# A change to a kernel

A Trainium2 kernel in Tile. Each change is traced through the code before it is run; then its result is given, and at the end why.

## The inputs

From the reference program:

~~~python
D_MODEL = 1024
BATCH = 1
SEQ = 512
DEPTH = 1
CHUNK = 64
Q_BLOCK = 128
PLE_DIM = 256
D_MIX = D_MODEL
D_ATTN = D_MIX // 2
D_CONV = D_MIX - D_ATTN
N_HEADS_A = 4
HEAD_DIM_V = D_ATTN // N_HEADS_A
HEAD_DIM_QK = HEAD_DIM_V // 2
CONV_WIDTH = 3
N_IN_PARTS = 8
D_IN = 4 * D_ATTN + 4 * D_CONV
EPS = 1e-6
SUBLN_EPS = 1e-5
DEPTH_2 = 2
N_MIXERS = 2
FOURIER_GROUPS = 4
FOURIER_GROUP_DIM = D_MODEL // FOURIER_GROUPS
RET_HEADS = 4
RET_QK_DIM = D_MODEL // RET_HEADS
RET_V_DIM = 2 * RET_QK_DIM
RET_CHUNK = 128
ROPE_BASE = 10000.0
D_FF = -(-8 * D_MODEL // (3 * 256)) * 256
_drawn_inputs = setup_inputs
def setup_inputs(seed=0):
    out = dict(first_inputs(seed))
    for name, value in second_inputs(seed + 1).items():
        if name != "x":
            out[name + "_2"] = value
    return out
def setup_inputs(seed=0):
    import zlib
    import numpy as np
    out = dict(_drawn_inputs(seed))
    spreads = {}
    factors = {'lambda_k1': 4.164,
     'lambda_q2': 4.39,
     'subln_gain': 6.354,
     'post_norm_gain': 4.275,
     'ple_norm_gain': 7.597,
     'b_ada_2': 5.312,
     'norm_mix_g_2': 44.333,
     'norm_ffn_g_2': 8.0,
     'final_norm_g_2': 8.049,
     'b_ada_final_2': 4.289}
    for name, (base, spread) in spreads.items():
        noise = np.random.default_rng([zlib.crc32(name.encode()), seed]).standard_normal(out[name].shape)
        drawn = base * np.exp(spread * noise) if base else spread * noise
        out[name] = __import__('jax').numpy.asarray(drawn.astype(out[name].dtype))
    for name, factor in factors.items():
        out[name] = (out[name] * factor).astype(out[name].dtype)
    return out
~~~

## The kernel

This version passes the check below. Parts that the changes do not touch are left out, as marked.

~~~python
import math
import numpy as np
import concourse.bacc as bacc
import concourse.bass as bass
import concourse.tile as tile
from concourse import mybir
from concourse.bass_utils import run_bass_kernel_spmd
F32 = mybir.dt.float32
R = mybir.dt.float32r
BF = mybir.dt.bfloat16
AF = mybir.ActivationFunctionType
ALU = mybir.AluOpType
AXX = mybir.AxisListType.X
D = 1024
T = 512
KD = 8
FT = 22
NEG = -3.0e38
VEC_SIZES = [
    ("pre", 8), ("post", 8), ("pleg", 8), ("subln", 1), ("conv", 12), ("bada", 112),
    ("nmix", 16), ("nffn", 16), ("nfin", 8), ("mask", 1), ("nmask", 1),
]
VEC = {}
# ... lines 24 to 27 left out
NVEC = _o
N_ADA = 112
N_CHUNK = 2 + 32 + 8 + 8 + 3 + 8 + 44 + 22 + 48 + 16 + 44 + 22
FOUR_FIRST = 2 + 32 + 8 + 8 + 3
FOUR = range(FOUR_FIRST, FOUR_FIRST + 8)
class Prog:
    def __init__(self, nc, tc, io, pools):
        self.nc, self.tc, self.io = nc, tc, io
        self.sb, self.tp, self.sp, self.cp, self.pp = pools
        self.n = 0
        self.plan = []
        self.pos = 0
        self.raw = {}
        self.wt = {}
        self.n_dma = 0
        self.n_prep = 0
        self.ahead = 4
        self.cur = -1
        self.hold = False
        self.raw_ahead = 3
        self.ada_dma = 0
        self.ada_done = 0
        self.ada_raw = {}
        self.ada_credit = 0.0
        self.ada_rate = 0.0
        self.ada_limit = N_ADA
    def name(self, s):
        self.n += 1
        return f"{s}{self.n}"
    def big(self, shape=(128, 2, 512), dt=F32, name="b"):
        return self.sb.tile(list(shape), dt, tag="b", name=self.name(name))
    def tmp(self, shape=(128, 512), dt=F32, name="t"):
        return self.tp.tile(list(shape), dt, tag="t", name=self.name(name))
    def small(self, w, name="s"):
        return self.sp.tile([128, w], F32, tag="s", name=self.name(name))
    def const(self, shape, name, dt=F32):
        return self.cp.tile(list(shape), dt, tag=name, name=name)
    def bank(self, name="ps"):
        return self.pp.tile([128, 512], F32, tag="ps", name=self.name(name))
    def dma_to(self, upto):
        nc = self.nc
        while self.n_dma < min(upto, N_CHUNK):
            t = self.big((128, 1024), F32, "raw")
            nc.sync.dma_start(t, self.io["ws"][self.n_dma])
            self.raw[self.n_dma] = t
            self.n_dma += 1
    def prep(self):
        nc = self.nc
        c = self.n_prep
        self.dma_to(c + 1)
        raw = self.raw.pop(c)
        if c in FOUR:
            comb = self.big((128, 4, 2, 128), F32, "comb")
            rv = raw.rearrange("p (g a c) -> p g a c", g=4, a=2)
            nc.vector.scalar_tensor_tensor(
                comb[:, :, 0, :], rv[:, :, 1, :], self.vec("mask", 0), rv[:, :, 0, :], ALU.mult, ALU.add)
            nc.vector.scalar_tensor_tensor(
                comb[:, :, 1, :], rv[:, :, 0, :], self.vec("nmask", 0), rv[:, :, 1, :], ALU.mult, ALU.add)
            raw = comb.rearrange("p g a c -> p (g a c)")
        H = self.big((128, 1024), R, "wh")
        L = self.big((128, 1024), R, "wl")
        nc.scalar.copy(H, raw)
        nc.vector.tensor_tensor(L, raw, H.bitcast(F32), op=ALU.subtract)
        self.wt[c] = (H, L)
        self.n_prep += 1
        self.dma_to(c + 1 + self.raw_ahead)
    def touch(self, c):
        self.cur = c
        while self.n_prep <= c:
            self.prep()
        self.wt.pop(c - 6, None)
        if not self.hold:
            self.tick()
    def tick(self):
        if self.n_prep < min(self.cur + 1 + self.ahead, N_CHUNK):
            self.prep()
        self.ada_credit += self.ada_rate
        while self.ada_credit >= 1.0:
            self.ada_credit -= 1.0
            self.ada_step()
    def block(self, key, width=1):
        c, b = divmod(self.pos, 8)
        assert b + width <= 8
        if b == 0:
            self.touch(c)
        for i in range(width):
            self.plan.append(key + (i,) if width > 1 else key)
        self.pos += width
        H, L = self.wt[c]
        s = slice(b * 128, (b + width) * 128)
        return H[:, s], L[:, s]
    def pad_chunk(self):
        while self.pos % 8:
            self.plan.append(None)
            self.pos += 1
    def ada_load(self, upto):
        while self.ada_dma < min(upto, N_ADA):
            t = self.big((128, 1024), F32, "ada")
            self.nc.sync.dma_start(t, self.io["wada"][self.ada_dma])
            self.ada_raw[self.ada_dma] = t
            self.ada_dma += 1
    def ada_step(self):
        n = self.ada_done
        if n >= self.ada_limit:
            return
        self.ada_load(n + 1)
        junk = self.tmp((128, 1024), BF, "junk")
        self.nc.vector.tensor_tensor_reduce(
            out=junk, in0=self.ada_raw.pop(n), in1=self.cact, scale=1.0, scalar=0.0,
            op0=ALU.mult, op1=ALU.add, accum_out=self.mod[:, n:n + 1])
        self.ada_done += 1
        self.ada_load(min(n + 3, self.ada_limit))
    def ada_need(self, upto):
        while self.ada_done < upto:
            self.ada_step()
    def mod_bias(self, a, b):
        self.ada_need(b)
        self.nc.vector.tensor_tensor(self.mod[:, a:b], self.mod[:, a:b], self.vecs[:, VEC["bada"] + a:VEC["bada"] + b], op=ALU.add)
    def mod_gain(self, name, sc, gain):
        g = self.const((128, 8), name)
        self.nc.vector.scalar_tensor_tensor(g, self.mod[:, sc:sc + 8], 1.0, gain, ALU.add, ALU.mult)
        return g
    def vec(self, name, i):
        o = VEC[name] + i
        return self.vecs[:, o:o + 1]
    def mm3(self, ps, w, r, first, last):
        te = self.nc.tensor
        te.matmul(ps, w[0], r[0], start=first, stop=False)
        te.matmul(ps, w[0], r[1], start=False, stop=False)
        te.matmul(ps, w[1], r[0], start=False, stop=last)
    def split(self, H, L, src, scale=None):
        nc = self.nc
        if scale is None:
            nc.scalar.copy(H, src)
            nc.vector.tensor_tensor(L, src, H.bitcast(F32), op=ALU.subtract)
        else:
            nc.scalar.mul(H, src, scale)
            nc.vector.scalar_tensor_tensor(L, src, scale, H.bitcast(F32), ALU.mult, ALU.subtract)
    def hl(self, t, sl=slice(None)):
        return t[:, 0, sl], t[:, 1, sl]
    def rstd(self, out, parts, dim, eps):
# ... lines 169 to 171 left out
        ps = self.bank("st")
# ... lines 173 to 178 left out
        nc.scalar.activation(out, pv, AF.Sqrt, bias=eps, scale=1.0 / dim)
        nc.vector.reciprocal(out, out)
    def gemm_group(self, name, ms, ks, rhs, nk=None):
        ps = {m: self.bank() for m in ms}
        nk = len(ks)
        for i, k in enumerate(ks):
            for m in ms:
                w = self.block((name, k, m))
                self.mm3(ps[m], w, rhs(k), i == 0, i == nk - 1)
        return ps
    def gemm_tile(self, name, m, ks, rhs):
        ps = self.bank()
        nk = len(ks)
        for i, k in enumerate(ks):
            w = self.block((name, k, m))
            self.mm3(ps, w, rhs(k), i == 0, i == nk - 1)
        return ps
class Norm:
    def __init__(self, p, x, gain, shift, eps, view=None):
        self.p, self.x, self.gain, self.shift, self.eps = p, x, gain, shift, eps
        self.view = view or (lambda ap, hf: ap if hf is None else ap[:, hf * 256:(hf + 1) * 256])
        self.acc = p.tmp(name="acc")
        self.rs = None
        self.cnt = {}
        self.last = {}
    def add(self, k, hf=None):
        p, nc = self.p, self.p.nc
        c = self.cnt.get(hf, 0)
        self.cnt[hf] = c + 1
        src = self.view(self.x(k), hf)
        acc = self.view(self.acc, hf)
        if c == 0:
            nc.scalar.square(acc, src)
            return
        sq = p.tmp(name="sq")
        dst = self.view(sq, hf)
        nc.scalar.square(dst, src)
        if c == KD - 1:
            self.last[hf] = dst
        else:
            nc.vector.tensor_tensor(acc, acc, dst, op=ALU.add)
    def stat(self, hf=None):
        p = self.p
        if self.rs is None:
            self.rs = p.tmp(name="rstd")
        out = self.view(self.rs, hf)
        p.rstd(out, [self.view(self.acc, hf), self.last[hf]], D, self.eps)
    def normed(self, k, hf=None):
        p, nc = self.p, self.p.nc
        t = p.tmp(name="nt")
        tv = self.view(t, hf)
        nc.vector.scalar_tensor_tensor(
            tv, self.view(self.x(k), hf), self.gain[:, k:k + 1], self.view(self.rs, hf), ALU.mult, ALU.mult)
        return tv
    def make(self, h, k, hf=None):
        p, nc = self.p, self.p.nc
        tv = self.normed(k, hf)
        H, L = self.view(h[k][:, 0, :], hf), self.view(h[k][:, 1, :], hf)
        if self.shift is None:
            p.split(H, L, tv)
        else:
            sh = self.shift[:, k:k + 1]
            nc.scalar.activation(H, tv, AF.Identity, bias=sh, scale=1.0)
            nc.vector.scalar_tensor_tensor(L, tv, sh, H.bitcast(F32), ALU.add, ALU.subtract)
def emit(nc, tc, io):
    with (
        tc.tile_pool(name="big", bufs=43) as sb,
        tc.tile_pool(name="tmp", bufs=11) as tp,
        tc.tile_pool(name="small", bufs=16) as sp,
        tc.tile_pool(name="const", bufs=1) as cp,
        tc.tile_pool(name="psum", bufs=8, space=bass.MemoryType.PSUM) as pp,
        tc.manual_schedule(),
    ):
        p = Prog(nc, tc, io, (sb, tp, sp, cp, pp))
        body(p)
        assert p.pos == N_CHUNK * 8, (p.pos, N_CHUNK * 8)
        assert p.ada_done == N_ADA
        return p.plan
def body(p):
    nc, io = p.nc, p.io
    V, S, TE = nc.vector, nc.scalar, nc.tensor
    pT = p.big(name="pT")
    nc.sync.dma_start(pT, io["pT"])
    p.dma_to(1)
    p.vecs = p.const((128, NVEC), "vecs")
    nc.sync.dma_start(p.vecs, io["vecs"])
    xp = []
    for i in range(4):
        t = p.big(name="x")
        nc.sync.dma_start(t, io["xT"][:, 2 * i:2 * i + 2, :])
        xp.append(t)
        if i == 1:
            p.dma_to(2)
    x0 = lambda k: xp[k // 2][:, k % 2, :]
    craw = p.big((128, 1024), F32, "craw")
    nc.sync.dma_start(craw, io["crep"])
    misc = p.const((128, 256 + 256), "misc")
    nc.sync.dma_start(misc, io["misc"])
    ident = misc[:, 0:128]
    p.dma_to(2 + p.raw_ahead)
    p.ones = p.const((128, 128), "ones")
    V.memset(p.ones, 1.0)
    eps6 = p.const((128, 1), "eps6")
    V.memset(eps6, 1e-6)
    eps5 = p.const((128, 1), "eps5")
    V.memset(eps5, 1e-5)
    p.mod = p.const((128, N_ADA), "mod")
    KS = list(range(KD))
    ph = [p.big(dt=R, name="ph") for _ in range(2)]
    p.split(*p.hl(ph[0]), pT[:, 0, :])
    p.prep()
    p.split(*p.hl(ph[1]), pT[:, 1, :])
    p.hold = True
    nrm = Norm(p, x0, p.vecs[:, VEC["pre"]:VEC["pre"] + 8], None, eps6)
    ev = [p.big(name="e") for _ in range(4)]
    e = lambda k: ev[k // 2][:, k % 2, :]
    ple = Norm(p, e, p.vecs[:, VEC["pleg"]:VEC["pleg"] + 8], None, eps6)
    h = [p.big(dt=R, name="h") for _ in range(KD)]
    for m in range(8):
        ps = p.gemm_tile("w_ple_proj", m, [0, 1], lambda k: p.hl(ph[k]))
        V.tensor_copy(e(m), ps)
        ple.add(m)
        if m == 0:
            p.prep()
        nrm.add(m)
    nrm.stat()
    p.prep()
    for k in range(KD):
        nrm.make(h, k)
        if k % 2:
            p.prep()
    ple.stat()
    for k in range(KD):
        V.scalar_tensor_tensor(e(k), e(k), ple.gain[:, k:k + 1], ple.rs, ALU.mult, ALU.mult)
    p.hold = False
    hr = lambda k: p.hl(h[k])
    p.cact = p.const((128, 1024), "cact")
    S.activation(p.cact, craw, AF.Silu)
    p.ada_rate = 0.85
    p.ada_load(2)
    lm = misc[:, 256:512].rearrange("p (a b) -> p a b", a=4)
    lprod = p.tmp((128, 128), name="lp")
    V.tensor_tensor(lprod.rearrange("p (a b) -> p a b", a=2), lm[:, 0:2, :], lm[:, 2:4, :], op=ALU.mult)
    lsum = p.small(2, "ls")
    V.tensor_reduce(lsum, lprod.rearrange("p (a b) -> p a b", a=2), axis=AXX, op=ALU.add)
    lam = p.const((128, 2), "lam")
    S.activation(lsum, lsum, AF.Exp)
    V.memset(lam[:, 0:1], 1.0)
    V.scalar_tensor_tensor(lam[:, 1:2], lsum[:, 1:2], -0.2, lsum[:, 0:1], ALU.add, ALU.subtract)
    sg08 = p.const((128, 1), "sg08")
    V.tensor_scalar_mul(sg08, p.vec("subln", 0), 0.8)
    QK = {}
    def qk_evac(name, hd, ps):
        t = p.big(dt=R, name=name)
        H, L = p.hl(t)
        p.split(H, L, ps, 0.125 if name == "q" else None)
        QK[name, hd] = t
    W_Q, W_K, W_V, W_ZA, W_B, W_C, W_U, W_ZC = (4 * i for i in range(8))
    ps = p.gemm_group("w_in", [W_Q, W_K, W_Q + 1, W_K + 1], KS, hr)
    qk_evac("q", 0, ps[W_Q])
    qk_evac("k", 0, ps[W_K])
    qk_evac("q", 1, ps[W_Q + 1])
    qk_evac("k", 1, ps[W_K + 1])
    strips = [p.big(name="strip") for _ in range(2)]
    for i in range(2):
        nc.sync.dma_start(strips[i], io["strip"][:, 2 * i:2 * i + 2, :])
    def vproj(name, m0, center, between):
        ps = [p.bank("v") for _ in range(4)]
        for k in range(KD):
            w = p.block((name, k, m0), 4)
            for s in range(4):
                p.mm3(ps[s], p.hl(h[k], slice(s * 128, s * 128 + 128)), w, k == 0, k == KD - 1)
            if between:
                between(k)
        out = []
        for s in range(4):
            t = p.big(dt=R, name="v")
            H, L = p.hl(t)
            if center:
                c = p.tmp(name="vc")
                sm = p.small(1, "vs")
                S.activation(c, ps[s], AF.Copy, accum_out=sm)
                S.mul(sm, sm, -1.0 / 512.0)
                S.activation(H, ps[s], AF.Identity, bias=sm, scale=1.0)
# ... lines 363 to 392 left out
        V.tensor_tensor(sm, sm, lam, op=ALU.mult)
# ... lines 394 to 401 left out
        ps = p.bank("tr")
# ... lines 403 to 406 left out
        src = ps[:, 0:128 * lo].rearrange("p (j c) -> p j c", j=lo)
        cs = slice(128 * i, 128 * i + 128)
# ... lines 409 to 416 left out
        ps = p.bank("pv")
# ... lines 418 to 436 left out
    first = merged + [[("c", 0), ("c", 1)]]
    second = [
        [("a", 2, 0), ("a", 2, 1)], [("a", 2, 2), ("b", 2, 0), ("b", 2, 1)], [("a", 2, 3), ("b", 2, 2)],
        [("a", 3, 0), ("a", 3, 1), ("b", 2, 3)], [("a", 3, 2), ("b", 3, 0), ("b", 3, 1), ("c", 2)],
        [("a", 3, 3), ("b", 3, 2)], [("b", 3, 3)], [("c", 3)],
    ]
    def run_units(us):
        for u in us:
            {"a": att_a, "b": att_b, "c": att_c}[u[0]](*u[1:])
# ... lines 446 to 454 left out
        ps = p.gemm_tile("w_in", base + j, KS, hr)
# ... lines 456 to 504 left out
    for hd in range(4):
        t = p.tmp(name="an")
        V.scalar_tensor_tensor(t, at(hd), sg08, held["rs", hd], ALU.mult, ALU.mult)
        V.tensor_tensor(t, t, held["za", hd // 2][:, hd % 2, :], op=ALU.mult)
        mixed[hd] = p.big(dt=R, name="mix")
        p.split(*p.hl(mixed[hd]), t)
    mr = lambda k: p.hl(mixed[k])
    mx = [p.big(name="mx") for _ in range(4)]
    mxv = lambda k: mx[k // 2][:, k % 2, :]
    post = Norm(p, mxv, p.vecs[:, VEC["post"]:VEC["post"] + 8], None, eps6)
    KO = [4, 5, 6, 7, 0, 1, 2, 3]
    ps = p.gemm_group("w_out", [0, 1, 2, 3], KO, mr)
    for m in range(4):
        V.tensor_copy(mxv(m), ps[m])
        for hf in range(2):
            post.add(m, hf)
    xh = [p.big(dt=R, name="xh") for _ in range(KD)]
    def mix_evac(m, hf, ps):
        V.tensor_copy(post.view(mxv(m), hf), ps)
    def make_x(k, hf):
        t = post.normed(k, hf)
        xv = post.view(x(k), hf)
        V.tensor_tensor(xv, xv, t, op=ALU.add)
        p.split(post.view(xh[k][:, 0, :], hf), post.view(xh[k][:, 1, :], hf), xv)
    xr = lambda k: p.hl(xh[k])
    dummy = p.const((128, 1), "dummy")
    def tail(name, ms, ks, rhs, evac, norm, make):
        blocks = {}
        p.hold = True
        def half(m, hf):
            ps = p.bank("tl")
            for i, k in enumerate(ks):
                if hf == 0:
                    blocks[k, m] = p.block((name, k, m))
                r = rhs(k)
                p.mm3(ps[:, :256], blocks[k, m], (norm.view(r[0], hf), norm.view(r[1], hf)), i == 0, i == len(ks) - 1)
            return ps[:, :256]
        n = len(ms)
        for i, m in enumerate(ms):
            evac(m, 0, half(m, 0))
            norm.add(m, 0)
            if i != n - 1:
                p.tick()
        per = [0] + [KD * (i + 1) // (n - 1) - KD * i // (n - 1) for i in range(n - 1)]
        k0 = 0
        for i, m in enumerate(ms):
            ps = half(m, 1)
            if i == 0:
                S.activation(dummy, eps6, AF.Sqrt)
            if i == 1:
                norm.stat(0)
            evac(m, 1, ps)
            norm.add(m, 1)
            for k in range(k0, k0 + per[i]):
                make(k, 0)
            k0 += per[i]
        p.hold = False
    def head(name, ms, h, norm, make):
        ps = {m: p.bank("hd") for m in ms}
        blocks = {}
        p.hold = True
        for k in range(KD):
            for m in ms:
                blocks[k, m] = p.block((name, k, m))
                p.mm3(ps[m][:, 0:256], blocks[k, m], p.hl(h[k], slice(0, 256)), k == 0, k == KD - 1)
            if k == 1:
                norm.stat(1)
            if k >= 3:
                make(k - 3, 1)
        for k in range(KD - 3, KD):
            make(k, 1)
        for k in range(KD):
            for m in ms:
                p.mm3(ps[m][:, 256:512], blocks[k, m], p.hl(h[k], slice(256, 512)), k == 0, k == KD - 1)
            if k % 2:
                p.tick()
        p.hold = False
        return ps
    tail("w_out", [4, 5, 6, 7], KO, mr, mix_evac, post, make_x)
    def gate_evac(m, hf, ps, view):
        t = p.tmp(name="gt")
        tv = view(t, hf)
        S.activation(tv, ps, AF.Sigmoid)
        V.tensor_tensor(tv, tv, view(e(m), hf), op=ALU.mult)
        xv = view(x(m), hf)
        V.tensor_tensor(xv, xv, tv, op=ALU.add)
    p.mod_bias(0, 16)
    G = p.mod_gain("G0", 8, p.vecs[:, VEC["nmix"]:VEC["nmix"] + 8])
    def inter(ap, hf):
        if hf is None:
            return ap
        return ap.rearrange("p (a b c) -> p b a c", a=2, b=2)[:, hf]
    n0 = Norm(p, x, G, p.mod[:, 0:8], eps6, view=inter)
    ps = head("w_ple_gate", [0, 1, 2, 3], xh, post, make_x)
    for m in range(4):
        gate_evac(m, None, ps[m], lambda ap, hf: ap)
        for hf in range(2):
            n0.add(m, hf)
    hpm = [p.big((128, 2, 2, 256), R, "hpm") for _ in range(KD)]
    def make_pm(k, hf):
        t = n0.normed(k, hf)
        sh = n0.shift[:, k:k + 1]
        t2 = p.tmp((128, 2, 2, 128), F32, "t2")
        S.activation(t2[:, 0], t, AF.Identity, bias=sh, scale=1.0)
        cs = slice(128 * hf, 128 * hf + 128)
        V.tensor_tensor(t2[:, 1, 0], t2[:, 0, 0], t2[:, 0, 1], op=ALU.add)
        V.tensor_tensor(t2[:, 1, 1], t2[:, 0, 0], t2[:, 0, 1], op=ALU.subtract)
        p.split(hpm[k][:, 0, :, cs], hpm[k][:, 1, :, cs], t2[:, 1])
    def gate_tail(m, hf, ps):
        gate_evac(m, hf, ps.rearrange("p (a c) -> p a c", a=2), inter)
    tail("w_ple_gate", [4, 5, 6, 7], KS, xr, gate_tail, n0, make_pm)
    tf = [p.block(("dft", j, 0), 2) for j in range(2)]
    UH = {}
    UL = {}
    def stage1(s):
        for pm in range(2):
            UH[pm, s] = p.big((128, 2, 4, 128), R, "UH")
            UL[pm, s] = p.big((128, 2, 4, 128), R, "UL")
        for gq in range(2):
            for pm in range(2):
                ps = p.bank("f1")
                for gi in range(2):
                    g = gq * 2 + gi
                    for j in range(2):
                        t = hpm[2 * g + j]
                        w = (t[:, 0, pm, 128 * s:128 * s + 128], t[:, 1, pm, 128 * s:128 * s + 128])
                        p.mm3(ps[:, 256 * gi:256 * gi + 256], w, tf[j], j == 0, j == 1)
                src = ps.rearrange("p (g a c) -> p a g c", g=2, a=2)
                p.split(UH[pm, s][:, :, 2 * gq:2 * gq + 2, :], UL[pm, s][:, :, 2 * gq:2 * gq + 2, :], src)
    stage1(0)
    n0.stat(1)
    for k in range(KD):
        make_pm(k, 1)
        if k in (3, 7):
            p.tick()
    stage1(1)
    tt = {}
    for eo in range(2):
        for cs in range(2):
            for s in range(2):
                tt[eo, cs, s] = p.block(("dftt", 4 * eo + 2 * cs + s, 0), 2)
    p.pad_chunk()
    f = [p.big(dt=R, name="f") for _ in range(8)]
    fps = p.bank("f128")
    for eo in range(2):
        for s in range(2):
            w = tuple(u[eo, s].rearrange("p a g c -> p (a g c)")[:, 512:1024].rearrange("p (m q) -> p m q", q=4)[:, :, 0]
                      for u in (UH, UL))
            p.mm3(fps[:, 256 * eo:256 * eo + 256], w, tt[eo, 0, s], s == 0, s == 1)
    f128 = p.tmp(name="f128")
    for g in range(4):
        for ab in range(2):
            ps = p.bank("f2")
            for eo in range(2):
                for s in range(2):
                    w = (UH[eo, s][:, ab, g, :], UL[eo, s][:, ab, g, :])
                    p.mm3(ps[:, 256 * eo:256 * eo + 256], w, tt[eo, ab, s], s == 0, s == 1)
            t = f[2 * g + ab]
            ov = lambda i, t=t: t[:, i, :].rearrange("p (t e) -> p e t", e=2)
            p.split(ov(0), ov(1), ps.rearrange("p (e t) -> p e t", e=2))
            if ab == 1:
                src = fps[32 * g:32 * g + 1].rearrange("p (e t) -> p e t", e=2)
                p.split(ov(0)[0:1], ov(1)[0:1], src)
            else:
                p.tick()
    fr = lambda k: p.hl(f[k])
    p.mod_bias(16, 48)
    def res_evac(gcol):
        def ev_(m, hf, ps):
            xv = x(m) if hf is None else x(m)[:, hf * 256:(hf + 1) * 256]
            V.scalar_tensor_tensor(xv, ps, p.mod[:, gcol + m:gcol + m + 1], xv, ALU.mult, ALU.add)
        return ev_
    class Four:
        pass
    def four_group(ms):
        ps = {m: p.bank() for m in ms}
        bl = {}
        for m in ms:
            for k in range(KD):
                bl[k, m] = p.block(("four", k, m))
        for k in range(KD):
            for m in ms:
                p.mm3(ps[m], bl[k, m], fr(k), k == 0, k == KD - 1)
        return ps
    nf = []
    G1 = p.mod_gain("G1", 32, p.vecs[:, VEC["nffn"]:VEC["nffn"] + 8])
    n1 = Norm(p, x, G1, p.mod[:, 24:32], eps6)
    ev1 = res_evac(16)
    for ms in ((0, 1), (2, 3)):
        ps = four_group(ms)
        for m in ms:
            ev1(m, None, ps[m])
            for hf in range(2):
                n1.add(m, hf)
    def layer_tail(name, ms, ks, rhs, ev_, norm):
        hh = [p.big(dt=R, name="h") for _ in range(KD)]
        make = lambda k, hf: norm.make(hh, k, hf)
        tail(name, ms, ks, rhs, ev_, norm, make)
        return hh, make
    def ffn(layer, h, norm, make, gcol, next_norm):
        name_in, name_out = f"ffn_in{layer}", f"ffn_out{layer}"
        hrr = lambda k: p.hl(h[k])
        hid = {}
        def pair_evac(m, pg, pu):
            t = p.tmp(name="sg")
            S.activation(t, pg, AF.Silu)
            V.tensor_tensor(t, pu, t, op=ALU.mult)
            hid[m] = p.big(dt=R, name="hid")
            p.split(*p.hl(hid[m]), t)
        ps = head(name_in, [0, FT, 1, FT + 1], h, norm, make)
        pair_evac(0, ps[0], ps[FT])
        pair_evac(1, ps[1], ps[FT + 1])
        ev_ = res_evac(gcol)
        hdr = lambda k: p.hl(hid[k])
        nh = FT // 2
        for half in range(2):
            for m in range(half * nh, half * nh + nh):
                if m in hid:
                    continue
                pg = p.gemm_tile(name_in, m, KS, hrr)
                pu = p.gemm_tile(name_in, FT + m, KS, hrr)
                pair_evac(m, pg, pu)
            ks = list(range(half * nh, half * nh + nh))
            if half == 1:
                nn = next_norm()
            ps = p.gemm_group(name_out, [0, 1, 2, 3], ks, hdr)
            for m in range(4):
                ev_(m, None, ps[m])
                if half == 1:
                    for hf in range(2):
                        nn.add(m, hf)
            if half == 0:
                for m in range(4, 8):
                    ev_(m, None, p.gemm_tile(name_out, m, ks, hdr))
            else:
                return nn, ks, hdr, ev_, name_out
    hh, make = layer_tail("four", [4, 5, 6, 7], KS, fr, ev1, n1)
    def norm2():
        p.mod_bias(48, 64)
        G2 = p.mod_gain("G2", 56, p.vecs[:, VEC["nmix"] + 8:VEC["nmix"] + 16])
        return Norm(p, x, G2, p.mod[:, 48:56], eps6)
    n2, ks, hdr, ev_, nm = ffn(0, hh, n1, make, 40, norm2)
    hh, make2 = layer_tail(nm, [4, 5, 6, 7], ks, hdr, ev_, n2)
# ... lines 748 to 757 left out
    for hd in range(4):
# ... lines 759 to 785 left out
        def scores(j):
            ps = p.bank("rs")
            for d in range(2):
                p.mm3(ps, p.hl(kk[d], slice(128 * j, 128 * j + 128)), p.hl(q[d]), d == 0, d == 1)
            t = p.tmp(name="sd")
            V.tensor_tensor(t, ps, strip[:, 384 - 128 * j:896 - 128 * j], op=ALU.mult)
            o = p.big(dt=R, name="sd")
            p.split(*p.hl(o), t)
            sd.append(o)
        def between(k):
            if k in (4, 5, 6, 7):
                scores(k - 4)
        vv = vproj("ret_in", 16 + 4 * hd, True, between)
        sgt = [p.big(name="sgt") for _ in range(2)]
        def gtile(d):
            ps = p.gemm_tile("ret_in", 32 + 4 * hd + d, KS, hrr)
            S.activation(sgt[d // 2][:, d % 2, :], ps, AF.Silu)
# ... lines 803 to 821 left out
        rs = p.tmp(name="rrs")
# ... lines 823 to 834 left out
        if hd % 2 == 1:
            ks = list(range(4 * hd - 4, 4 * hd + 4))
            orr = lambda k: p.hl(outs[k])
            ps = p.gemm_group("ret_out", [0, 1, 2, 3], ks, orr)
            for m in range(4):
                evr(m, None, ps[m])
                if hd == 3:
                    for hf in range(2):
                        n3.add(m, hf)
            if hd == 1:
                for m in range(4, 8):
                    evr(m, None, p.gemm_tile("ret_out", m, ks, orr))
                for k in ks:
                    outs.pop(k)
    hh, make3 = layer_tail("ret_out", [4, 5, 6, 7], ks, orr, evr, n3)
    def norm4():
        p.mod_bias(96, 112)
        G4 = p.mod_gain("G4", 104, p.vecs[:, VEC["nfin"]:VEC["nfin"] + 8])
        return Norm(p, x, G4, p.mod[:, 96:104], eps6)
    n4, ks, hdr, ev_, nm = ffn(1, hh, n3, make3, 88, norm4)
    ot = {}
    def make_out(k, hf):
        t = n4.normed(k, hf)
        if k % 2 == 0:
            ot[hf] = p.tmp((128, 2, 256), F32, "o")
        S.activation(ot[hf][:, k % 2, :], t, AF.Identity, bias=n4.shift[:, k:k + 1], scale=1.0)
        if k % 2 == 1:
            nc.sync.dma_start(io["out"][:, k - 1:k + 1, 256 * hf:256 * hf + 256], ot[hf])
    tail(nm, [4, 5, 6, 7], ks, hdr, ev_, n4, make_out)
    n4.stat(1)
    for k in range(KD):
        make_out(k, 1)
def const_tables():
    f64 = np.float64
    pidx = np.arange(128)[:, None]
    c = np.arange(512)[None, :]
    strip = np.empty((128, 4, 512), np.float32)
    slopes = np.exp2(-8.0 * np.arange(1, 5, dtype=np.float32) / 4).astype(np.float32)
    for hd in range(4):
        dist = np.abs(pidx + 384 - c).astype(np.float32)
        s = -slopes[hd] * dist
        blocked = (c >= 384) & ((c - 384) // 64 > pidx // 64)
        strip[:, hd, :] = np.where(blocked, np.float32(-1e30), s)
    half = 128
    inv = (10000.0 ** (-np.arange(half, dtype=f64) / half))
    ang = inv[:, None] * np.arange(T, dtype=f64)[None, :]
    rope = np.stack([np.cos(ang), np.sin(ang)], axis=1).astype(np.float32)
    lg = np.log1p(-np.exp2(-5.0 - np.arange(4, dtype=f64)))
    ret = np.empty((4, 128, 896), np.float32)
    diff = np.arange(896)[None, :] - 384 - pidx
    for hd in range(4):
        fw = np.exp(lg[hd] * np.abs(diff))
        bw = np.exp(lg[3 - hd] * np.abs(diff))
        ret[hd] = (np.where(diff >= 0, fw, bw) / 16.0).astype(np.float32)
    j = np.arange(256, dtype=f64)[:, None]
    kk = np.arange(129, dtype=f64)[None, :]
    ph = 2.0 * np.pi * ((j * kk) % 256) / 256.0
    dft = np.concatenate([np.cos(ph[:, :128]), np.cos(ph[:, 128:129]), np.sin(ph[:, 1:128])], axis=1).astype(np.float32)
    s = np.arange(256, dtype=f64)[:, None]
    tt = np.arange(256, dtype=f64)[None, :]
    tabs = []
    for eo in range(2):
        ph = 2.0 * np.pi * ((s * (2 * tt + eo)) % 512) / 512.0
        for fn in (np.cos, np.sin):
            tabs.append(fn(ph) / math.sqrt(512.0 * 256.0))
    dftt = np.concatenate(tabs, axis=0).astype(np.float32)
    return strip, rope, ret, dft, dftt
def pack(plan, mats):
    ws = np.zeros((N_CHUNK, 128, 1024), np.float32)
    for i, key in enumerate(plan):
# ... lines 905 to 907 left out
        name, k, m = key[:3]
        if len(key) > 3:
            m = m + key[3]
        if name == "four":
            g, ab = divmod(k, 2)
            rows = g * 256 + (np.arange(128) if ab == 0 else np.concatenate([[128], np.arange(255, 128, -1)]))
            ws[c, :, b * 128:(b + 1) * 128] = mats["four"][rows, m * 128:(m + 1) * 128]
        else:
            ws[c, :, b * 128:(b + 1) * 128] = mats[name][k * 128:(k + 1) * 128, m * 128:(m + 1) * 128]
    return ws
def cols(a):
    return np.ascontiguousarray(np.asarray(a, np.float32).reshape(-1, 128).T)
def kernel(x, p, pre_norm_gain, w_in, lambda_q1, lambda_k1, lambda_q2, lambda_k2, subln_gain, conv_w,
           w_out, post_norm_gain, w_ple_proj, ple_norm_gain, w_ple_gate, c_2, w_ada_2, b_ada_2,
           norm_mix_g_2, norm_ffn_g_2, w_fourier_out_2, w_ret_in_2, w_ret_out_2, w_ffn_in_2,
           w_ffn_out_2, final_norm_g_2, w_ada_final_2, b_ada_final_2):
    nc = bacc.Bacc("TRN2", target_bir_lowering=False, num_devices=1)
    shapes = {
        "xT": (128, 8, 512), "pT": (128, 2, 512), "vecs": (128, NVEC), "misc": (128, 512),
        "crep": (128, 1024), "wada": (N_ADA, 128, 1024), "ws": (N_CHUNK, 128, 1024),
        "strip": (128, 4, 512), "rope": (128, 2, 512), "ret": (4, 128, 896),
    }
    io = {n: nc.dram_tensor(n, s, F32, kind="ExternalInput").ap() for n, s in shapes.items()}
    io["out"] = nc.dram_tensor("out", (128, 8, 512), F32, kind="ExternalOutput").ap()
    with tile.TileContext(nc) as tc:
        plan = emit(nc, tc, io)
    a = lambda v: np.asarray(v)
    strip, rope, ret, dft, dftt = const_tables()
    ffn_in, ffn_out = a(w_ffn_in_2), a(w_ffn_out_2)
# ... lines 937 to 940 left out
    }
    mask = np.ones((128, 1), np.float32)
    mask[0] = 0.0
    vec_parts = [
        cols(pre_norm_gain), cols(post_norm_gain), cols(ple_norm_gain), cols(subln_gain), cols(conv_w),
        np.concatenate([cols(b_ada_2), cols(b_ada_final_2)], axis=1),
        cols(norm_mix_g_2), cols(norm_ffn_g_2), cols(final_norm_g_2), mask, -mask,
    ]
    lamv = np.concatenate([a(v).reshape(1, 64) for v in (lambda_q1, lambda_q2, lambda_k1, lambda_k2)], axis=1)
    misc = np.concatenate([np.eye(128, dtype=np.float32), np.zeros((128, 128), np.float32),
                           np.broadcast_to(lamv, (128, 256))], axis=1)
    wada = np.concatenate([a(w_ada_2)[0], a(w_ada_2)[1], a(w_ada_final_2)], axis=1)
    arrays = {
        "xT": np.ascontiguousarray(a(x)[0].T.reshape(8, 128, 512).transpose(1, 0, 2)),
        "pT": np.ascontiguousarray(a(p)[0, 0].T.reshape(2, 128, 512).transpose(1, 0, 2)),
        "vecs": np.ascontiguousarray(np.concatenate(vec_parts, axis=1)),
        "misc": np.ascontiguousarray(misc),
        "crep": np.ascontiguousarray(np.broadcast_to(a(c_2), (128, 1024))),
        "wada": np.ascontiguousarray(wada.T).reshape(N_ADA, 128, 1024),
        "ws": pack(plan, mats),
        "strip": strip, "rope": rope, "ret": ret,
    }
    r = run_bass_kernel_spmd(nc, [arrays], core_ids=[0])
    out = np.asarray(r.results[0]["out"])
    return np.ascontiguousarray(out.transpose(1, 0, 2).reshape(1024, 512).T).reshape(1, 512, 1024)
~~~

## The check

Each version is built for the chip and then run in the instruction-level simulator with its race detector on. The run must end, and the outputs must be finite and agree with the reference within bounds. A version can fail by a data race, a semaphore race, a deadlock, NaN or inf, wrong values, a read of memory that it has not written, or a refusal by the build. The simulator fills memory that was never written with NaN and refuses most reads of bytes that still belong to an earlier tile. Tile gives a tile its slot at its first write; tiles of one tag take their slots in the order in which the code first writes them, while other ready work may be reordered; a deadlock over slots is found when the kernel is built.

## Change 1, to the kernel above

~~~diff
--- before.py
+++ after.py
@@ -41,7 +41,7 @@
         self.wt = {}
         self.n_dma = 0
         self.n_prep = 0
-        self.ahead = 4
+        self.ahead = 5
         self.cur = -1
         self.hold = False
         self.raw_ahead = 3
@@ -98,9 +98,13 @@
         self.wt.pop(c - 6, None)
         if not self.hold:
             self.tick()
-    def tick(self):
+    def tick(self, ada=True):
         if self.n_prep < min(self.cur + 1 + self.ahead, N_CHUNK):
             self.prep()
+            if ada and self.n_prep < min(self.cur + self.ahead - 1, N_CHUNK):
+                self.prep()
+        if not ada:
+            return
         self.ada_credit += self.ada_rate
         while self.ada_credit >= 1.0:
             self.ada_credit -= 1.0
@@ -230,16 +234,33 @@
         nc.vector.scalar_tensor_tensor(
             tv, self.view(self.x(k), hf), self.gain[:, k:k + 1], self.view(self.rs, hf), ALU.mult, ALU.mult)
         return tv
-    def make(self, h, k, hf=None):
+    def stages(self, h, hf=None):
         p, nc = self.p, self.p.nc
-        tv = self.normed(k, hf)
-        H, L = self.view(h[k][:, 0, :], hf), self.view(h[k][:, 1, :], hf)
-        if self.shift is None:
-            p.split(H, L, tv)
-        else:
-            sh = self.shift[:, k:k + 1]
-            nc.scalar.activation(H, tv, AF.Identity, bias=sh, scale=1.0)
-            nc.vector.scalar_tensor_tensor(L, tv, sh, H.bitcast(F32), ALU.add, ALU.subtract)
+        got = {}
+        def first(k):
+            got[k] = self.normed(k, hf)
+        def second(k):
+            tv = got.pop(k)
+            H, L = self.view(h[k][:, 0, :], hf), self.view(h[k][:, 1, :], hf)
+            if self.shift is None:
+                p.split(H, L, tv)
+            else:
+                sh = self.shift[:, k:k + 1]
+                nc.scalar.activation(H, tv, AF.Identity, bias=sh, scale=1.0)
+                nc.vector.scalar_tensor_tensor(L, tv, sh, H.bitcast(F32), ALU.add, ALU.subtract)
+        return [first, second]
+class Pipe:
+    def __init__(self, stages, n=KD):
+        self.stages, self.n, self.i = stages, n, 0
+    def step(self, count=1):
+        for _ in range(count):
+            for s, fn in enumerate(self.stages):
+                if 0 <= self.i - s < self.n:
+                    fn(self.i - s)
+            self.i += 1
+    def finish(self):
+        while self.i < self.n + len(self.stages) - 1:
+            self.step()
 def emit(nc, tc, io):
     with (
         tc.tile_pool(name="big", bufs=43) as sb,
@@ -258,8 +279,22 @@
     nc, io = p.nc, p.io
     V, S, TE = nc.vector, nc.scalar, nc.tensor
     pT = p.big(name="pT")
-    nc.sync.dma_start(pT, io["pT"])
-    p.dma_to(1)
+    nc.sync.dma_start(pT[:, 0, :], io["pT"][:, 0, :])
+    c0 = p.big((128, 1024), F32, "raw")
+    nc.sync.dma_start(c0[:, 0:512], io["ws"][0, :, 0:512])
+    nc.sync.dma_start(pT[:, 1, :], io["pT"][:, 1, :])
+    nc.sync.dma_start(c0[:, 512:1024], io["ws"][0, :, 512:1024])
+    p.n_dma = 1
+    xn = []
+    for i in range(4):
+        t = p.big((128, 1024), F32, "xn")
+        nc.sync.dma_start(t, io["xN"][:, i, :])
+        xn.append(t)
+        if i == 2:
+            p.dma_to(2)
+    misc = p.const((128, 256 + 256), "misc")
+    nc.sync.dma_start(misc, io["misc"])
+    ident = misc[:, 0:128]
     p.vecs = p.const((128, NVEC), "vecs")
     nc.sync.dma_start(p.vecs, io["vecs"])
     xp = []
@@ -267,15 +302,10 @@
         t = p.big(name="x")
         nc.sync.dma_start(t, io["xT"][:, 2 * i:2 * i + 2, :])
         xp.append(t)
-        if i == 1:
-            p.dma_to(2)
+        p.dma_to(3 + i)
     x0 = lambda k: xp[k // 2][:, k % 2, :]
     craw = p.big((128, 1024), F32, "craw")
     nc.sync.dma_start(craw, io["crep"])
-    misc = p.const((128, 256 + 256), "misc")
-    nc.sync.dma_start(misc, io["misc"])
-    ident = misc[:, 0:128]
-    p.dma_to(2 + p.raw_ahead)
     p.ones = p.const((128, 128), "ones")
     V.memset(p.ones, 1.0)
     eps6 = p.const((128, 1), "eps6")
@@ -285,37 +315,60 @@
     p.mod = p.const((128, N_ADA), "mod")
     KS = list(range(KD))
     ph = [p.big(dt=R, name="ph") for _ in range(2)]
-    p.split(*p.hl(ph[0]), pT[:, 0, :])
-    p.prep()
-    p.split(*p.hl(ph[1]), pT[:, 1, :])
+    W0 = (p.big((128, 1024), R, "wh"), p.big((128, 1024), R, "wl"))
+    for i in range(2):
+        p.split(*p.hl(ph[i]), pT[:, i, :])
+        cs = slice(512 * i, 512 * i + 512)
+        p.split(W0[0][:, cs], W0[1][:, cs], c0[:, cs])
+    p.wt[0] = W0
+    p.n_prep = 1
     p.hold = True
     nrm = Norm(p, x0, p.vecs[:, VEC["pre"]:VEC["pre"] + 8], None, eps6)
     ev = [p.big(name="e") for _ in range(4)]
     e = lambda k: ev[k // 2][:, k % 2, :]
     ple = Norm(p, e, p.vecs[:, VEC["pleg"]:VEC["pleg"] + 8], None, eps6)
     h = [p.big(dt=R, name="h") for _ in range(KD)]
+    hp = Pipe(nrm.stages(h))
+    ssq = p.small(4, "ssq")
+    diag = p.tmp(name="diag")
     for m in range(8):
         ps = p.gemm_tile("w_ple_proj", m, [0, 1], lambda k: p.hl(ph[k]))
-        V.tensor_copy(e(m), ps)
-        ple.add(m)
+        S.copy(e(m), ps)
         if m == 0:
             p.prep()
-        nrm.add(m)
-    nrm.stat()
+        if m in (1, 2, 3, 4):
+            junk = p.tmp((128, 1024), BF, "junk")
+            S.activation(junk, xn[m - 1], AF.Square, accum_out=ssq[:, m - 1:m])
+        if m == 4:
+            S.activation(ssq, ssq, AF.Sqrt, bias=eps6, scale=1.0 / D)
+            V.reciprocal(ssq, ssq)
+            for j in range(4):
+                V.tensor_scalar_mul(diag[:, 128 * j:128 * j + 128], ident, ssq[:, j:j + 1])
+            p.prep()
+        if m == 6:
+            nrm.rs = p.bank("rsb")
+            TE.matmul(nrm.rs, p.ones, diag, start=True, stop=True)
+    hp.step(3)
     p.prep()
-    for k in range(KD):
-        nrm.make(h, k)
-        if k % 2:
-            p.prep()
-    ple.stat()
-    for k in range(KD):
-        V.scalar_tensor_tensor(e(k), e(k), ple.gain[:, k:k + 1], ple.rs, ALU.mult, ALU.mult)
+    hp.step(2)
+    for m in range(4):
+        ple.add(m)
+    hp.step(2)
+    p.prep()
+    hp.finish()
+    for m in range(4, 8):
+        ple.add(m)
+    p.prep()
     p.hold = False
     hr = lambda k: p.hl(h[k])
     p.cact = p.const((128, 1024), "cact")
-    S.activation(p.cact, craw, AF.Silu)
-    p.ada_rate = 0.85
-    p.ada_load(2)
+    def after_head():
+        ple.stat()
+        S.activation(p.cact, craw, AF.Silu)
+        p.ada_load(2)
+        p.ada_rate = 0.9
+        for k in range(KD):
+            V.scalar_tensor_tensor(e(k), e(k), ple.gain[:, k:k + 1], ple.rs, ALU.mult, ALU.mult)
     lm = misc[:, 256:512].rearrange("p (a b) -> p a b", a=4)
     lprod = p.tmp((128, 128), name="lp")
     V.tensor_tensor(lprod.rearrange("p (a b) -> p a b", a=2), lm[:, 0:2, :], lm[:, 2:4, :], op=ALU.mult)
@@ -339,6 +392,7 @@
     qk_evac("k", 0, ps[W_K])
     qk_evac("q", 1, ps[W_Q + 1])
     qk_evac("k", 1, ps[W_K + 1])
+    after_head()
     strips = [p.big(name="strip") for _ in range(2)]
     for i in range(2):
         nc.sync.dma_start(strips[i], io["strip"][:, 2 * i:2 * i + 2, :])
@@ -521,11 +575,14 @@
     xh = [p.big(dt=R, name="xh") for _ in range(KD)]
     def mix_evac(m, hf, ps):
         V.tensor_copy(post.view(mxv(m), hf), ps)
-    def make_x(k, hf):
-        t = post.normed(k, hf)
-        xv = post.view(x(k), hf)
-        V.tensor_tensor(xv, xv, t, op=ALU.add)
-        p.split(post.view(xh[k][:, 0, :], hf), post.view(xh[k][:, 1, :], hf), xv)
+    def make_x(hf):
+        def first(k):
+            t = post.normed(k, hf)
+            xv = post.view(x(k), hf)
+            V.tensor_tensor(xv, xv, t, op=ALU.add)
+        def second(k):
+            p.split(post.view(xh[k][:, 0, :], hf), post.view(xh[k][:, 1, :], hf), post.view(x(k), hf))
+        return [first, second]
     xr = lambda k: p.hl(xh[k])
     dummy = p.const((128, 1), "dummy")
     def tail(name, ms, ks, rhs, evac, norm, make):
@@ -543,41 +600,39 @@
         for i, m in enumerate(ms):
             evac(m, 0, half(m, 0))
             norm.add(m, 0)
-            if i != n - 1:
-                p.tick()
-        per = [0] + [KD * (i + 1) // (n - 1) - KD * i // (n - 1) for i in range(n - 1)]
-        k0 = 0
+            if i < 2:
+                p.tick(False)
+        pipe = Pipe(make(0))
         for i, m in enumerate(ms):
             ps = half(m, 1)
             if i == 0:
                 S.activation(dummy, eps6, AF.Sqrt)
-            if i == 1:
                 norm.stat(0)
             evac(m, 1, ps)
             norm.add(m, 1)
-            for k in range(k0, k0 + per[i]):
-                make(k, 0)
-            k0 += per[i]
+            if i > 0:
+                pipe.step(3)
+        pipe.finish()
         p.hold = False
     def head(name, ms, h, norm, make):
         ps = {m: p.bank("hd") for m in ms}
         blocks = {}
         p.hold = True
+        pipe = Pipe(make(1))
         for k in range(KD):
             for m in ms:
                 blocks[k, m] = p.block((name, k, m))
                 p.mm3(ps[m][:, 0:256], blocks[k, m], p.hl(h[k], slice(0, 256)), k == 0, k == KD - 1)
-            if k == 1:
+            if k == 2:
                 norm.stat(1)
-            if k >= 3:
-                make(k - 3, 1)
-        for k in range(KD - 3, KD):
-            make(k, 1)
+        pipe.step(4)
         for k in range(KD):
             for m in ms:
                 p.mm3(ps[m][:, 256:512], blocks[k, m], p.hl(h[k], slice(256, 512)), k == 0, k == KD - 1)
+            pipe.step(2)
             if k % 2:
-                p.tick()
+                p.tick(False)
+        pipe.finish()
         p.hold = False
         return ps
     tail("w_out", [4, 5, 6, 7], KO, mr, mix_evac, post, make_x)
@@ -601,72 +656,91 @@
         for hf in range(2):
             n0.add(m, hf)
     hpm = [p.big((128, 2, 2, 256), R, "hpm") for _ in range(KD)]
-    def make_pm(k, hf):
-        t = n0.normed(k, hf)
-        sh = n0.shift[:, k:k + 1]
-        t2 = p.tmp((128, 2, 2, 128), F32, "t2")
-        S.activation(t2[:, 0], t, AF.Identity, bias=sh, scale=1.0)
+    def make_pm(hf):
         cs = slice(128 * hf, 128 * hf + 128)
-        V.tensor_tensor(t2[:, 1, 0], t2[:, 0, 0], t2[:, 0, 1], op=ALU.add)
-        V.tensor_tensor(t2[:, 1, 1], t2[:, 0, 0], t2[:, 0, 1], op=ALU.subtract)
-        p.split(hpm[k][:, 0, :, cs], hpm[k][:, 1, :, cs], t2[:, 1])
+        got = {}
+        def first(k):
+            t = n0.normed(k, hf)
+            t2 = p.tmp((128, 2, 2, 128), F32, "t2")
+            S.activation(t2[:, 0], t, AF.Identity, bias=n0.shift[:, k:k + 1], scale=1.0)
+            got[k] = t2
+        def second(k):
+            t2 = got[k]
+            V.tensor_tensor(t2[:, 1, 0], t2[:, 0, 0], t2[:, 0, 1], op=ALU.add)
+            V.tensor_tensor(t2[:, 1, 1], t2[:, 0, 0], t2[:, 0, 1], op=ALU.subtract)
+            S.copy(hpm[k][:, 0, :, cs], t2[:, 1])
+        def third(k):
+            t2 = got.pop(k)
+            V.tensor_tensor(hpm[k][:, 1, :, cs], t2[:, 1], hpm[k][:, 0, :, cs].bitcast(F32), op=ALU.subtract)
+        return [first, second, third]
     def gate_tail(m, hf, ps):
         gate_evac(m, hf, ps.rearrange("p (a c) -> p a c", a=2), inter)
     tail("w_ple_gate", [4, 5, 6, 7], KS, xr, gate_tail, n0, make_pm)
     tf = [p.block(("dft", j, 0), 2) for j in range(2)]
     UH = {}
     UL = {}
-    def stage1(s):
+    def stage1(s, gq):
+        if gq == 0:
+            for pm in range(2):
+                UH[pm, s] = p.big((128, 2, 4, 128), R, "UH")
+                UL[pm, s] = p.big((128, 2, 4, 128), R, "UL")
         for pm in range(2):
-            UH[pm, s] = p.big((128, 2, 4, 128), R, "UH")
-            UL[pm, s] = p.big((128, 2, 4, 128), R, "UL")
-        for gq in range(2):
-            for pm in range(2):
-                ps = p.bank("f1")
-                for gi in range(2):
-                    g = gq * 2 + gi
-                    for j in range(2):
-                        t = hpm[2 * g + j]
-                        w = (t[:, 0, pm, 128 * s:128 * s + 128], t[:, 1, pm, 128 * s:128 * s + 128])
-                        p.mm3(ps[:, 256 * gi:256 * gi + 256], w, tf[j], j == 0, j == 1)
-                src = ps.rearrange("p (g a c) -> p a g c", g=2, a=2)
-                p.split(UH[pm, s][:, :, 2 * gq:2 * gq + 2, :], UL[pm, s][:, :, 2 * gq:2 * gq + 2, :], src)
-    stage1(0)
+            ps = p.bank("f1")
+            for gi in range(2):
+                g = gq * 2 + gi
+                for j in range(2):
+                    t = hpm[2 * g + j]
+                    w = (t[:, 0, pm, 128 * s:128 * s + 128], t[:, 1, pm, 128 * s:128 * s + 128])
+                    p.mm3(ps[:, 256 * gi:256 * gi + 256], w, tf[j], j == 0, j == 1)
+            src = ps.rearrange("p (g a c) -> p a g c", g=2, a=2)
+            p.split(UH[pm, s][:, :, 2 * gq:2 * gq + 2, :], UL[pm, s][:, :, 2 * gq:2 * gq + 2, :], src)
+    stage1(0, 0)
     n0.stat(1)
-    for k in range(KD):
-        make_pm(k, 1)
-        if k in (3, 7):
-            p.tick()
-    stage1(1)
+    stage1(0, 1)
+    pipe = Pipe(make_pm(1))
+    pipe.step(3)
     tt = {}
     for eo in range(2):
         for cs in range(2):
             for s in range(2):
                 tt[eo, cs, s] = p.block(("dftt", 4 * eo + 2 * cs + s, 0), 2)
     p.pad_chunk()
+    fps = {}
+    def stage2(g, ab, s):
+        if s == 0:
+            fps[g, ab] = p.bank("f2")
+        for eo in range(2):
+            w = (UH[eo, s][:, ab, g, :], UL[eo, s][:, ab, g, :])
+            p.mm3(fps[g, ab][:, 256 * eo:256 * eo + 256], w, tt[eo, ab, s], s == 0 and eo == 0, s == 1 and eo == 1)
     f = [p.big(dt=R, name="f") for _ in range(8)]
-    fps = p.bank("f128")
+    def stage2_evac(g, ab):
+        t = f[2 * g + ab]
+        ov = lambda i: t[:, i, :].rearrange("p (t e) -> p e t", e=2)
+        p.split(ov(0), ov(1), fps.pop((g, ab)).rearrange("p (e t) -> p e t", e=2))
+        if ab == 1:
+            src = fps["n"][32 * g:32 * g + 1].rearrange("p (e t) -> p e t", e=2)
+            p.split(ov(0)[0:1], ov(1)[0:1], src)
+    for g in range(2):
+        for ab in range(2):
+            stage2(g, ab, 0)
+    pipe.step(3)
+    stage1(1, 0)
+    pipe.finish()
+    stage1(1, 1)
+    fps["n"] = p.bank("f128")
     for eo in range(2):
         for s in range(2):
             w = tuple(u[eo, s].rearrange("p a g c -> p (a g c)")[:, 512:1024].rearrange("p (m q) -> p m q", q=4)[:, :, 0]
                       for u in (UH, UL))
-            p.mm3(fps[:, 256 * eo:256 * eo + 256], w, tt[eo, 0, s], s == 0, s == 1)
-    f128 = p.tmp(name="f128")
+            p.mm3(fps["n"][:, 256 * eo:256 * eo + 256], w, tt[eo, 0, s], s == 0 and eo == 0, s == 1 and eo == 1)
     for g in range(4):
         for ab in range(2):
-            ps = p.bank("f2")
-            for eo in range(2):
-                for s in range(2):
-                    w = (UH[eo, s][:, ab, g, :], UL[eo, s][:, ab, g, :])
-                    p.mm3(ps[:, 256 * eo:256 * eo + 256], w, tt[eo, ab, s], s == 0, s == 1)
-            t = f[2 * g + ab]
-            ov = lambda i, t=t: t[:, i, :].rearrange("p (t e) -> p e t", e=2)
-            p.split(ov(0), ov(1), ps.rearrange("p (e t) -> p e t", e=2))
-            if ab == 1:
-                src = fps[32 * g:32 * g + 1].rearrange("p (e t) -> p e t", e=2)
-                p.split(ov(0)[0:1], ov(1)[0:1], src)
-            else:
-                p.tick()
+            if g >= 2:
+                stage2(g, ab, 0)
+            stage2(g, ab, 1)
+            stage2_evac(g, ab)
+            if ab == 0:
+                p.tick(False)
     fr = lambda k: p.hl(f[k])
     p.mod_bias(16, 48)
     def res_evac(gcol):
@@ -698,7 +772,7 @@
                 n1.add(m, hf)
     def layer_tail(name, ms, ks, rhs, ev_, norm):
         hh = [p.big(dt=R, name="h") for _ in range(KD)]
-        make = lambda k, hf: norm.make(hh, k, hf)
+        make = lambda hf: norm.stages(hh, hf)
         tail(name, ms, ks, rhs, ev_, norm, make)
         return hh, make
     def ffn(layer, h, norm, make, gcol, next_norm):
@@ -853,17 +927,20 @@
         return Norm(p, x, G4, p.mod[:, 96:104], eps6)
     n4, ks, hdr, ev_, nm = ffn(1, hh, n3, make3, 88, norm4)
     ot = {}
-    def make_out(k, hf):
-        t = n4.normed(k, hf)
-        if k % 2 == 0:
-            ot[hf] = p.tmp((128, 2, 256), F32, "o")
-        S.activation(ot[hf][:, k % 2, :], t, AF.Identity, bias=n4.shift[:, k:k + 1], scale=1.0)
-        if k % 2 == 1:
-            nc.sync.dma_start(io["out"][:, k - 1:k + 1, 256 * hf:256 * hf + 256], ot[hf])
+    def make_out(hf):
+        got = {}
+        def first(k):
+            got[k] = n4.normed(k, hf)
+        def second(k):
+            if k % 2 == 0:
+                ot[hf] = p.tmp((128, 2, 256), F32, "o")
+            S.activation(ot[hf][:, k % 2, :], got.pop(k), AF.Identity, bias=n4.shift[:, k:k + 1], scale=1.0)
+            if k % 2 == 1:
+                nc.sync.dma_start(io["out"][:, k - 1:k + 1, 256 * hf:256 * hf + 256], ot[hf])
+        return [first, second]
     tail(nm, [4, 5, 6, 7], ks, hdr, ev_, n4, make_out)
     n4.stat(1)
-    for k in range(KD):
-        make_out(k, 1)
+    Pipe(make_out(1)).finish()
 def const_tables():
     f64 = np.float64
     pidx = np.arange(128)[:, None]
@@ -923,7 +1000,7 @@
            w_ffn_out_2, final_norm_g_2, w_ada_final_2, b_ada_final_2):
     nc = bacc.Bacc("TRN2", target_bir_lowering=False, num_devices=1)
     shapes = {
-        "xT": (128, 8, 512), "pT": (128, 2, 512), "vecs": (128, NVEC), "misc": (128, 512),
+        "xT": (128, 8, 512), "xN": (128, 4, 1024), "pT": (128, 2, 512), "vecs": (128, NVEC), "misc": (128, 512),
         "crep": (128, 1024), "wada": (N_ADA, 128, 1024), "ws": (N_CHUNK, 128, 1024),
         "strip": (128, 4, 512), "rope": (128, 2, 512), "ret": (4, 128, 896),
     }
@@ -952,6 +1029,7 @@
     wada = np.concatenate([a(w_ada_2)[0], a(w_ada_2)[1], a(w_ada_final_2)], axis=1)
     arrays = {
         "xT": np.ascontiguousarray(a(x)[0].T.reshape(8, 128, 512).transpose(1, 0, 2)),
+        "xN": np.ascontiguousarray(a(x)[0].reshape(4, 128, 1024).transpose(1, 0, 2)),
         "pT": np.ascontiguousarray(a(p)[0, 0].T.reshape(2, 128, 512).transpose(1, 0, 2)),
         "vecs": np.ascontiguousarray(np.concatenate(vec_parts, axis=1)),
         "misc": np.ascontiguousarray(misc),
~~~

### Trace

1. The hunks in order.
- `ahead` goes from 4 to 5 (pool `big`, tag "b").
- `tick(ada=True)` gets a possible second `prep` and an early return.
- `Norm.make` becomes `stages`, and `Pipe` is new (tag "t").
- The loads are reordered: `pT` and chunk 0 by halves, four `xn` tiles, `misc` earlier, `dma_to(3 + i)`.
- `W0` is split by halves, and `n_prep = 1` is set by hand.
- The first norm now uses `ssq`, `diag` and PSUM bank `rsb`; `ple` is delayed into `after_head`.
- `make_x`, `tail` and `head` are pipelined.
- `make_pm` has three stages, `stage1(s, gq)` is split, and `stage2` holds PSUM banks in `fps`.
- `layer_tail` and `make_out` are adapted, and input `xN` is added.

2. Chunk 0. `c0` is loaded as columns 0:512 and 512:1024, with `p.n_dma = 1`. `p.split(W0[0][:, cs], ...)` for i=0,1 covers all 1024 columns of both H and L before `p.wt[0] = W0`. The first `block` calls `touch(0)`; `n_prep` is 1, so no prep runs and `raw[0]` is never popped. `dma_to(2)` and then `dma_to(3..6)` load chunks 1 to 5. The prep at m=0 takes chunk 1, and m=4 opens chunk 1, which is prepared. This closes.

3. Does the new first norm compute the same rstd? `xN` is `reshape(4,128,1024).transpose(1,0,2)`, so `xn[j]` holds token 128j+p on partition p. Square with `accum_out=ssq[:, m-1:m]` for m=1..4 writes all four columns before `S.activation(ssq, ssq, AF.Sqrt, bias=eps6, scale=1.0 / D)`. That no memset precedes it matches `S.activation(c, ps[s], AF.Copy, accum_out=sm)` in `vproj`, where a fresh `sm` is used directly. The four `diag` blocks fill all 512 columns. `ones.T @ diag` puts the rstd of token n in column n of every partition, matching the layout of `xT`. The matmul has 512 fp32 columns, one bank.

`normed` then reads `x` from SBUF and `rs` from PSUM. The Trainium skill's PSUM page lets a VectorE instruction take at most one tensor from PSUM, and here there is exactly one. `nrm.acc` is never written and so takes no slot; the old `f128 = p.tmp(...)` was equally unwritten.

4. Is `cact` or `ple.rs` read early? `ada_rate` stays 0.0 until `after_head`, so the touches of chunks 2 to 5 in the first `w_in` group trigger no `ada_step`. `after_head` runs `ple.stat()`, then `S.activation(p.cact, craw, AF.Silu)`, then sets the rate to 0.9. All eight `ple.add` calls precede it. `e` is scaled there, before any gate reads it. No early read remains.

5. Pipe order in `tail` and `head`. In `tail`, `stat(0)` comes after eight `add(m, 0)`: four from the earlier group, four from the first pass. At i=1,2,3 `step(3)` runs, nine steps, which is exactly 8+2-1.

In `head`, `stat(1)` at k=2 precedes `step(4)`, which completes second(0..2). The second pass at k reads `h[k]` half 1; seconds are done through 2+2k before that k, capped at 7. k=0 needs 0, k=3 needs 3 against 7, k=7 needs 7. For `make_x`, `second` reads `x(k)` after `first(k)` added to it, and the gates modify `x` only after `head` returns. Order holds.

6. Fourier halves. `stage1(1, 0)` reads `hpm[0..3]` columns 128:256. Before it, `pipe.step(3)` ran twice: six steps give first 0..5, second 0..4, third 0..3. H and L of tiles 0..3 are therefore just complete. `pipe.finish()` precedes `stage1(1, 1)`, which reads 4..7. `stage1(0, ·)` reads only columns 0:128 written in `tail`. `stage2(g<2, ab, 0)` follows both halves of `stage1(0, ·)`.

7. Do the two accumulations that share a bank destroy each other? The start flag is `s == 0 and eo == 0`. For g=0, ab=0 the eo=0 matmul clears the bank's bits and writes columns 0:256. The eo=1 matmul has start False on columns 256:512, whose bits are clear, so it overwrites. At s=1 both halves find set bits and add. This is the skill's PSUM idiom of `first_mm` on the first matmul only, with disjoint columns. `fps["n"]` runs eo=0 s=0, s=1, then eo=1 s=0 overwriting and s=1 adding, with stop at the end. Values are right.

8. PSUM slots: four `f2` banks stay open while `stage1(1, ·)` takes four `f1` banks and `f128` takes one. Would that lock? The `f1` banks are drained by `p.split` with no dependence on the open banks, so at `f128` four are held and the rest can free. A strict ring of eight would give `f128` the slot of `f2`(0,0) and lock. However, the old code held `f128` across eight later `f2` banks, and the eighth would have landed on its slot before its last read; that code passes, so slots come from a free set. From g=2 on, each evacuated bank frees one. No deadlock.

9. Slots of "b", 43. At first sight `ahead = 5` adds two tiles everywhere. Running it corrects that: six chunks are prepared before `w_in` instead of seven, `touch(2)` makes it seven, and each touch preps one, so the lead stays at 4 as before. The second prep needs `n_prep < cur + 4`, so it only lifts a lead to 3.

In the gate `head`: x 4, e 4, xh 8, mx 4, then at most 8 weight chunks (16), raws 3, ada 2, which is 41.

In the Fourier part: `touch(50)` preps 52 and 53, `touch(52)` ends at `n_prep` 56, and ticks stop at 58. At the end: x 4, U 8, f 8, chunks 50..57 16, raws 3, ada 2, which is 41; one `comb` during a prep stays within 43.

In `ffn`: x 4, h 8, hid 11, even six chunks 12, raws 3, ada 2, which is 40. In the FFN `tail`: 34 before `hh`, and three chunks free before the first two `hh` tiles. The retention body is partly left out; its `head`-style entry makes four ticks from lead 0, so lead 4 again under either limit, provided the entry in the unseen lines is that.

10. Slots of "t", 11. `make_pm` at `first(i)` holds one `nt` and `t2` of i, i-1, i-2; with `acc`, `rs` and the last `sq` this is 7. An ada `junk` between makes 8. `stages` holds two `nt`. The output pipe adds one "o" tile. All fit, and sizes remain 2 KiB.

11. Remaining interfaces. Block order is unchanged: dft, dftt, pad, then four, so `p.pos` still ends at `N_CHUNK * 8`. The calls with `make2` sit in left-out lines; `head` takes the new form `make(1)`. `make_out` takes a new `ot` tile for even k, writes it for every k and sends it after odd k, in order through `second`. The widest `small` grows by at most a few bytes per slot.

12. Weighing. No step found a fault. The riskiest new access is the interleaved pair of groups in each `f2` bank, closed by the flags `s == 0 and eo == 0` and `s == 1 and eo == 1`. Next is the nearly full "b" pool, closed by the lead of 4, with the retention lines unseen. The forecast is that the version passes, with residual doubt on a slot deadlock.

Verdict before the run: it passes the check (chance of passing: 82 in 100).

### Result

The version passed the check.

## Why change 1 passed

A near version read memory that it had not written, or went out of bounds:

~~~text
RuntimeError: Attempt to read data for sbuf tensor hpm568_2885 (id: 468) accessed memory that's potentially conflicting with
  - wh529_2626 (line 58, 
~~~

From that version to this one:

~~~diff
--- before.py
+++ after.py
@@ -712,5 +712,5 @@
         for eo in range(2):
             w = (UH[eo, s][:, ab, g, :], UL[eo, s][:, ab, g, :])
-            p.mm3(fps[g, ab][:, 256 * eo:256 * eo + 256], w, tt[eo, ab, s], s == 0 and eo == 0, s == 1)
+            p.mm3(fps[g, ab][:, 256 * eo:256 * eo + 256], w, tt[eo, ab, s], s == 0 and eo == 0, s == 1 and eo == 1)
     f = [p.big(dt=R, name="f") for _ in range(8)]
     def stage2_evac(g, ab):
@@ -724,5 +724,5 @@
         for ab in range(2):
             stage2(g, ab, 0)
-    pipe.step(2)
+    pipe.step(3)
     stage1(1, 0)
     pipe.finish()
@@ -733,5 +733,5 @@
             w = tuple(u[eo, s].rearrange("p a g c -> p (a g c)")[:, 512:1024].rearrange("p (m q) -> p m q", q=4)[:, :, 0]
                       for u in (UH, UL))
-            p.mm3(fps["n"][:, 256 * eo:256 * eo + 256], w, tt[eo, 0, s], s == 0 and eo == 0, s == 1)
+            p.mm3(fps["n"][:, 256 * eo:256 * eo + 256], w, tt[eo, 0, s], s == 0 and eo == 0, s == 1 and eo == 1)
     for g in range(4):
         for ab in range(2):
~~~

The tightest place is the count of pipe steps before `stage1(1, 0)`. That call reads H and L of `hpm[0]` to `hpm[3]`, columns 128:256, because it uses `hpm[2 * g + j]` with g = 0, 1.

`Pipe.step` runs stage s on index `i - s`, and `make_pm` has three stages, the last writing L. After `pipe.step(3)` twice, i runs 0..5: `first` has done 0..5, `second` 0..4, `third` 0..3. The fourth tile's L is finished by the very last step. `pipe.finish()` then completes 4..7 before `stage1(1, 1)`.

The near version had `pipe.step(2)` there, five steps in all, so `third` had done only 0..2. The matmul would read `hpm[3][:, 1, :, 128:256]` before its writer in program order. Those bytes still belonged to an earlier tile, and the message names an `hpm` tile against `wh529`, an old weight tile of the same tag "b". The message gives no index; by the count above, `hpm[3]` is the only tile that this call reads before its writer.

The rule comes from the check: most reads of bytes that still belong to an earlier tile are refused. The other two changed lines leave the `stop` flag on the bank's last matmul alone; the message does not concern them.

On a chip. No chip run of this version is shown, and a pass in the simulator leaves that open.

The trace in hindsight. Step 6 decided it: "first 0..5, second 0..4, third 0..3" recounts exactly, and it calls tiles 0..3 "just complete", which is the margin the near version lost.

Step 9 has a false statement: "each touch preps one, so the lead stays at 4 as before". Its own "`touch(2)` makes it seven" gives n_prep 7 at cur 2, a lead of 4; but the limit is cur + 6, so a later `tick` after a held section can lift the lead to 5, as its own "`touch(52)` ends at `n_prep` 56" and "ticks stop at 58" show. Its "each touch preps one" does not hold everywhere either, since it says itself that "`touch(50)` preps 52 and 53". Step 12 repeats the fault with "closed by the lead of 4".

Steps 9 and 11 rest in part on left-out lines (retention, `make2`); step 8 argued slots from the passing code. The pass settles the doubts about slots in "b" and PSUM for the build.

To carry over. When a loop is turned into a staged pipe, count for each reader which index the last stage has finished, not the first; here n steps of three stages complete only n - 2 tiles.
